# A change to a kernel

A Trainium2 kernel in raw Bass. Each change is traced through the code before it is run; then its result is given, and at the end why.

## The inputs

From the reference program:

~~~python
D_MODEL = 2048
BATCH = 1
SEQ = 1024
DEPTH = 1
DEC_BATCH = 8
DEC_SEQ = 8
PAST_LEN = 1024
PAGE_SIZE = 128
HEAD_DIM = 128
DIL_PAIRS = ((128, 1), (512, 4), (2048, 16))
N_GROUPS_A = len(DIL_PAIRS)
HEADS_PER_GROUP_A = 4
N_QH_A = N_GROUPS_A * HEADS_PER_GROUP_A
N_KVH_A = HEADS_PER_GROUP_A
WIDTH_A = HEADS_PER_GROUP_A * HEAD_DIM
WINDOW_MAX = 2048
N_QH_B = 8
N_KVH_B = 2
WIDTH_B = N_QH_B * HEAD_DIM
N_IDX_HEADS = 4
IDX_DIM = 64
TOPK_MAX = 256
BLOCK = 128
ROPE_THETA = 10000.0
EPS = 1e-6
SPLIT_SIZES = (N_QH_A * HEAD_DIM, N_KVH_A * HEAD_DIM, N_KVH_A * HEAD_DIM, WIDTH_A,
               N_QH_B * HEAD_DIM, N_KVH_B * HEAD_DIM, N_KVH_B * HEAD_DIM, WIDTH_B,
               N_IDX_HEADS * IDX_DIM, IDX_DIM, N_IDX_HEADS, D_MODEL, D_MODEL)
D_IN = sum(SPLIT_SIZES)
kernel_name = 'hybrid_dilated_dsa_gated_decode_step'
_drawn_inputs = setup_inputs
def setup_inputs(seed: int = 0) -> dict:
    key = jax.random.key(seed)
    ks = jax.random.split(key, 20)
    n_pages = PAST_LEN // PAGE_SIZE
    n_pool = (5 * DEC_BATCH * n_pages + 3) // 4
    win_buf = min(WINDOW_MAX, PAST_LEN)
    def nrm(k, shape, s=1.0):
        return s * jax.random.normal(k, shape, jnp.float32)
    page_table = jax.random.permutation(ks[7], n_pool)[: DEC_BATCH * n_pages].reshape(DEC_BATCH, n_pages).astype(jnp.int32)
    return {
        'x_prompt': nrm(ks[0], (BATCH, SEQ, D_MODEL)),
        'x_sample': nrm(ks[1], (DEC_BATCH, DEC_SEQ, D_MODEL)),
        'cache_win_k': nrm(ks[2], (DEPTH, DEC_BATCH, win_buf, N_KVH_A, HEAD_DIM)),
        'cache_win_v': nrm(ks[3], (DEPTH, DEC_BATCH, win_buf, N_KVH_A, HEAD_DIM)),
        'cache_k': nrm(ks[4], (DEPTH, n_pool, PAGE_SIZE, N_KVH_B, HEAD_DIM)),
        'cache_v': nrm(ks[5], (DEPTH, n_pool, PAGE_SIZE, N_KVH_B, HEAD_DIM)),
        'cache_idx_k': nrm(ks[6], (DEPTH, n_pool, PAGE_SIZE, IDX_DIM)),
        'page_table': page_table,
        'c_prompt': nrm(ks[8], (BATCH, D_MODEL)),
        'c_sample': nrm(ks[9], (DEC_BATCH, D_MODEL)),
        'g_norm': 1.0 + nrm(ks[10], (DEPTH, D_MODEL), 0.02),
        'w_ada': nrm(ks[11], (DEPTH, D_MODEL, 3 * D_MODEL), D_MODEL ** -0.5),
        'b_ada': nrm(ks[12], (DEPTH, 3 * D_MODEL), 0.02),
        'w_in': nrm(ks[13], (DEPTH, D_MODEL, D_IN), D_MODEL ** -0.5),
        'w_pa': nrm(ks[14], (DEPTH, WIDTH_A, D_MODEL), WIDTH_A ** -0.5),
        'w_pb': nrm(ks[15], (DEPTH, WIDTH_B, D_MODEL), WIDTH_B ** -0.5),
        'w_out': nrm(ks[16], (DEPTH, D_MODEL, D_MODEL), D_MODEL ** -0.5),
        'g_final': 1.0 + nrm(ks[17], (D_MODEL,), 0.02),
    }
def setup_inputs(seed=0):
    import zlib
    import numpy as np
    out = dict(_drawn_inputs(seed))
    spreads = {}
    factors = {'g_norm': 3.166, 'g_final': 2.826}
    for name, (base, spread) in spreads.items():
        noise = np.random.default_rng([zlib.crc32(name.encode()), seed]).standard_normal(out[name].shape)
        drawn = base * np.exp(spread * noise) if base else spread * noise
        out[name] = __import__('jax').numpy.asarray(drawn.astype(out[name].dtype))
    for name, factor in factors.items():
        out[name] = (out[name] * factor).astype(out[name].dtype)
    return out
~~~

## The kernel

This version passes the check below. Parts that the changes do not touch are left out, as marked.

~~~python
from contextlib import ExitStack
import numpy as np
import concourse.bass as bass
from concourse import mybir
F32 = mybir.dt.float32
F32R = mybir.dt.float32r
BF16 = mybir.dt.bfloat16
I32 = mybir.dt.int32
ALU = mybir.AluOpType
ACT = mybir.ActivationFunctionType
AX = mybir.AxisListType.X
P = 128
D = 2048
KT = D // P
SEQ = 1024
NB, NT = 8, 8
SMP = NB * NT
TOK = SEQ + SMP
QT = SEQ // P
TT = QT + 1
PAST = 1024
PAGES = PAST // P
POOL_PAGES = 80
HD = 128
HA, HB, KVB, GRP = 4, 8, 2, 3
IH, ID = 4, 64
# ... lines 27 to 31 left out
CHUNKS = ((0, 384), (384, 736), (736, 1088))
# ... lines 33 to 37 left out
N_IDX = 3
N_MAIN = 44
# ... lines 40 to 45 left out
ADA_C = 256
# ... lines 47 to 52 left out
        half = dim // 2
# ... lines 54 to 98 left out
def need(eng, sem, value):
    if not (isinstance(value, int) and value <= 0):
        eng.wait_ge(sem, value)
def decode_step(nc, ins, outs, scr):
    ctx = ExitStack()
    with ctx:
        base = (nc.sbuf_base + 63) // 64 * 64
        def at(name, shape, dt, off):
            return nc.alloc_sbuf_tensor_at(name, shape, dt, offset=base + off)
        def sem(name):
            return ctx.enter_context(nc.semaphore(name))
        banks = ctx.enter_context(nc.psum_tensor("banks", [P, 8, 512], F32))
        ident = at("ident", [P, P], F32, 0)
# ... lines 112 to 120 left out
        H_HI, H_LO = 4352, 4352 + KT * TOK * 4
        h_hi = at("h_hi", [P, KT, TOK], F32R, H_HI)
        h_lo = at("h_lo", [P, KT, TOK], F32R, H_LO)
        xn_t = at("xn_t", [P, KT, TOK], F32, H_LO)
        W0 = H_LO + KT * TOK * 4
        w_hi = at("w_hi", [P, 2, KT, P], F32R, W0)
        w_lo = at("w_lo", [P, 2, KT, P], F32R, W0 + 16384)
        w_raw = at("w_raw", [P, KT, P], F32, W0 + 32768)
        rot_cos = at("rot_cos", [P, TOK], F32, W0 + 40960)
        rot_sin = at("rot_sin", [P, TOK], F32, W0 + 45312)
        col = at("col", [P, 2, TOK], F32, W0 + 49664)
        rot_a = at("rot_a", [P, 2, 384], F32, W0 + 58368)
        rot_b = at("rot_b", [P, 2, 384], F32, W0 + 61440)
        gate_w = at("gate_w", [P, KT, P], F32, W0 + 40960)
        c_late = at("c_late", [P, KT, 32], F32, W0 + 58368)
        gate_r = at("gate_r", [P, P], F32, W0 + 60416)
        fold_late = at("fold_late", [P, 9], F32, W0 + 60928)
        work = at("work", [P, TOK], F32, W0 + 64512)
        best8 = at("best8", [P, 8], F32, W0 + 68864)
        pages_g = [at(f"pages_g{g}", [P, PAGES // 2, NB, ID], F32, W0 + 8192 + 16384 * g) for g in range(2)]
# ... lines 141 to 149 stand in the diff
        qi_t = at("qi_t", [P, 2, TOK], F32, W0 + 49664)
        ki_two = at("ki_two", [P, TOK], F32, W0 + 64512)
        pages_n = at("pages_n", [1, NB * PAGES], I32, 4064)
        x_in = [at(f"x_in{i}", [P, D], F32, off) for i, off in enumerate((W0, W0 + 8192, W0 + 24576))]
        x_sq = at("x_sq", [P, D], F32, W0 + 16384)
        c_rows = at("c_rows", [9, D], F32, W0 + 24576)
        c_silu = at("c_silu", [9, D], F32, W0 + 32768)
        bada_r = at("bada_r", [48, P], F32, W0 + 40960)
        gn_r = at("gn_r", [KT, P], F32, W0 + 41472)
        c_pad = at("c_pad", [P, KT, 32], F32, W0 + 67136)
        ada_w = [at(f"ada_w{i}", [P, KT, ADA_C], F32, off) for i, off in
                 enumerate((W0 + 49664, H_HI + 36864, H_HI + 53248, W0 + 32768))]
        ADA_AT = lambda n: 3 if n % 3 == 1 and n >= 10 else n % 3
        w_aside = at("w_aside", [P, KT, P], F32, W0 + 40960)
        mod_r = at("mod_r", [P, ADA_C], F32, W0 + 66048)
        fold = at("fold", [P, 9], F32, W0 + 67072)
# ... lines 166 to 191 left out
        w_lo_set = sem("w_lo_set")
        chunk_done = sem("chunk_done")
        chunk_free = sem("chunk_free")
        rot_ready = sem("rot_ready")
        rot_set = sem("rot_set")
        idx_landed = sem("idx_landed")
        idx_copies = sem("idx_copies")
        idx_pages = sem("idx_pages")
        idx_zeroed = sem("idx_zeroed")
        wi_turned = sem("wi_turned")
        idx_turned = sem("idx_turned")
        ki_stored = sem("ki_stored")
        idx_copied = sem("idx_copied")
        idx_pair_set = sem("idx_pair_set")
        own_set = sem("own_set")
        score_done = sem("score_done")
        relu_set = sem("relu_set")
        acc_step = sem("acc_step")
        acc_set = sem("acc_set")
        acc_stored = [sem(f"acc_stored{i}") for i in range(2)]
# ... lines 212 to 217 left out
        w_in = ins["w_in"][0]
        w_ada = ins["w_ada"][0]
        def load_tile(sp, t, src, width=P):
            need(sp, w_lo_set, t)
            sp.dma_start(w_raw[:, :, 0:width], src.rearrange("(k p) n -> p k n", p=P)).then_inc(w_landed, 16)
        def raw_of(t):
            return {1: w_aside, N_IDX: w_first}.get(t, w_raw) if isinstance(t, int) else w_raw
        def split_hi(act, t, par, width=P):
# ... lines 226 to 231 left out
            nc.scalar.copy(w_hi[:, par, :, 0:width], raw[:, :, 0:width]).then_inc(w_hi_set, 1)
        def split_lo(dve, t, par, width=P):
            raw = raw_of(t)
            dve.wait_ge(w_hi_set, t + 1)
            nc.vector.tensor_tensor(w_lo[:, par, :, 0:width], raw[:, :, 0:width], w_hi[:, par, :, 0:width],
                                    ALU.subtract).then_inc(w_lo_set, 1)
        def products(pe, t, par, width=P):
            pe.wait_ge(w_lo_set, t + 1)
            for c, (a, b) in enumerate(CHUNKS):
                need(pe, chunk_free, 3 * t + c - 2)
                for k in range(KT):
                    dst = banks[0:width, c, 0:b - a]
                    nc.tensor.matmul(dst, w_hi[:, par, k, 0:width], h_hi[:, k, a:b], start=(k == 0), stop=False)
                    nc.tensor.matmul(dst, w_hi[:, par, k, 0:width], h_lo[:, k, a:b], start=False, stop=False)
                    mm = nc.tensor.matmul(dst, w_lo[:, par, k, 0:width], h_hi[:, k, a:b], start=False,
                                          stop=(k == KT - 1))
                mm.then_inc(chunk_done, 1)
        IDX_BANKS = ((0, 1, 2), (4, 5, 6), (3, 0, 1))
        def first_products(pe, t, part):
            pe.wait_ge(w_lo_set, t + 1)
            for k in part:
                pe.wait_ge(lo_set, k + 1)
                for c, (a, b) in enumerate(CHUNKS):
                    dst = banks[:, IDX_BANKS[t][c], 0:b - a]
                    nc.tensor.matmul(dst, w_hi[:, t, k, :], h_hi[:, k, a:b], start=(k == 0), stop=False)
                    nc.tensor.matmul(dst, w_hi[:, t, k, :], h_lo[:, k, a:b], start=False, stop=False)
# ... lines 258 to 275 stand in the diff
                n, s, bank = b - a, (t + c) % 2, IDX_BANKS[t][c]
                need(dve, rot_set, 3 * t + c - 1)
                dve.wait_ge(chunk_done, 3 * t + c + 1)
                if t == 2:
                    nc.vector.tensor_copy(wi_r[rows:rows + IH, a:b], banks[rows:rows + IH, bank, 0:n])
                for q in range(0, rows, half):
                    o = q + half if q // half % 2 == 0 else q - half
                    nc.vector.tensor_tensor(rot_b[o:o + half, s, 0:n], banks[q:q + half, bank, 0:n],
                                            rot_sin[q:q + half, a:b], ALU.mult)
                nc.vector.tensor_tensor(rot_a[0:rows, s, 0:n], banks[0:rows, bank, 0:n], rot_cos[0:rows, a:b],
                                        ALU.mult).then_inc(chunk_free, 1)
                dve.wait_ge(chunk_free, 3 * t + c + 1)
                if t == 2:
                    nc.vector.tensor_tensor(ki_two[rows:2 * rows, a:b], rot_a[0:rows, s, 0:n], rot_b[0:rows, s, 0:n], ALU.add)
                dst = ki_two if t == 2 else qi_t[:, t, :]
                nc.vector.tensor_tensor(dst[0:rows, a:b], rot_a[0:rows, s, 0:n], rot_b[0:rows, s, 0:n],
                                        ALU.add).then_inc(rot_set, 1)
        def last_products(pe, t, par, b0, part):
            for x in part:
                k = LAST_ORDER[x]
                for c, (a, b) in enumerate(CHUNKS):
                    if x == 0 and b0 == 0:
                        pe.wait_ge(chunk_free, 3 * t + c - 2)
# ... lines 299 to 302 left out
                    if x == KT - 1:
                        mm.then_inc(chunk_done, 1)
            return mm
        def leave_act(act, t, par, earlier, func, b0=0):
            need(act, col_stored[par], 16 * earlier)
            for c, (a, b) in enumerate(CHUNKS):
                act.wait_ge(chunk_done, 3 * t + c + 1)
                act.wait_ge(chunk_free, 3 * t + c)
                nc.scalar.activation(col[:, par, a:b], banks[:, b0 + c, 0:b - a], func).then_inc(chunk_free, 1)
        def leave_rotated(dve, t, par, earlier, rotated, half, rows=P, plain=0, between=None,
                          classes=False):
            need(dve, col_stored[par], 16 * earlier)
            for c, (a, b) in enumerate(CHUNKS):
                n, s = b - a, (par + c) % 2
                need(dve, rot_set, rotated + c - 1)
                dve.wait_ge(chunk_done, 3 * t + c + 1)
# ... lines 319 to 325 left out
                nc.vector.tensor_tensor(rot_a[0:rows, s, 0:n], banks[0:rows, c, 0:n], rot_cos[0:rows, a:b],
                                        ALU.mult).then_inc(chunk_free, 1)
                dve.wait_ge(chunk_free, 3 * t + c + 1)
# ... lines 329 to 340 left out
                add.then_inc(rot_set, 1)
# ... lines 342 to 353 left out
        IDX_SRC = [(w_in[:, COL_QI:COL_QI + P], P), (w_in[:, COL_QI + P:COL_QI + 2 * P], P),
                   (w_in[:, COL_KI:COL_KI + ID + IH], ID + IH)]
        T_QC = T_QA + HA
        RUNS = [(T_QA, 2, "rot", False), (T_QC, 4, "rot", True), (T_KA, 2, "rot", False), (T_VA, 2, ACT.Copy, False),
                (T_ZA, 2, ACT.Silu, False), (T_QB, 4, "rot", True), (T_KB, 1, "rot", False), (T_VB, 1, ACT.Copy, False),
                (T_ZB, 4, ACT.Silu, True), *[(T_G + 8 * n, 4, ACT.Sigmoid, True) for n in range(4)]]
        ROT_ALL = 3 * N_IDX + sum(6 * run[1] for run in RUNS if run[2] == "rot")
        ROUNDS = TOPK // 8 // 8
        LAST_ORDER = (*range(0, 6), *range(12, 15), *range(6, 12), 15)
# ... lines 363 to 369 stand in the diff
        HIDDEN = 4 * TT
        A0 = H_HI
        k_t = at("k_t", [P, HA + KVB, TOK], F32, A0)
        VW = (HA + KVB) * HD
        v_tok = at("v_tok", [P, TT, VW], F32, A0 + 26112)
        q_tile = [at(f"q_tile{i}", [P, HA + HB, P], F32, A0 + off) for i, off in enumerate((53760, 76288))]
        o_tok = [at(f"o_tok{i}", [P, (HA + HB) * HD], F32, A0 + off) for i, off in enumerate((64000, 86528))]
        o_t = [at(f"o_t{i}", [P, HA + HB, P], F32, A0 + off) for i, off in enumerate((70144, 120320))]
        keep_f = at("keep_f", [P, SEQ], F32, A0 + 92672)
        p_small = [at(f"p_small{i}", [P, 4 * P], F32, A0 + 96768 + 2048 * i) for i in range(3)]
        p_big = [at(f"p_big{i}", [P, SEQ], F32, A0 + off) for i, off in enumerate((102912, 82432, 196992))]
        p_t = at("p_t", [P, 2, SEQ], F32, A0 + 112128)
        mask_b = at("mask_b", [P, 4 * P], BF16, A0 + 126464)
        keep_b = at("keep_b", [P, 2, SEQ], BF16, A0 + 130304)
# ... lines 384 to 387 left out
        v_t = at("v_t", [P, HA + KVB, TOK], F32, H_LO)
# ... lines 389 to 466 left out
        C_TURN = lambda m: 5 if m % 2 and m >= NC // 4 else T_BANK
        C_OUT = (7, 2)
        V_STEPS = range(C_LAG, C_LAG + CLS)
        V_BANK = (1, 5)
# ... lines 471 to 499 left out
        def flat(bank, rows, width):
            return banks[0:rows, bank:bank + (width + 511) // 512, :].rearrange("p b n -> p (b n)")[:, 0:width]
        def columns_stored(eng):
            eng.wait_ge(col_stored[0], 16 * ((N_PROJ - N_IDX) // 2))
            eng.wait_ge(col_stored[1], 16 * ((N_PROJ - N_IDX) // 2))
        def store_keys_values(sp, part):
            sp.wait_ge(kv_act, 2 * TT)
            sp.wait_ge(kv_dve, 3 * TT)
            for src, cols, big, small in ((k_tok, (0, 512), "win_k_prompt", "win_k_sample"),
# ... lines 509 to 515 left out
                sp.dma_start(flat_rows(outs[small]), src[0:SMP, QT, a:b]).then_inc(kv_stored, 16)
# ... lines 517 to 529 left out
        def sp_attention(sp):
# ... lines 531 to 557 left out
            for x, (a, b) in enumerate(KV_PARTS):
                sp.dma_start(kiT[:, a:b], proj[2, 0:ID, a:b]).then_inc(kv_landed[x], 16)
            sp.wait_ge(ada_folded, ADA_N + ADA_G)
            sp.dma_start(mask_f[:], ins["mask_p"]).then_inc(small_in, 16)
            sp.wait_ge(w_lo_set, N_PROJ)
# ... lines 563 to 566 left out
            sp.wait_ge(mask_stored, 16 * len(PICKS))
# ... lines 568 to 579 left out
            def load_keep(i):
                sp.dma_start(keep_f[:, 0:(i + 1) * P], scr["keep"][i - 2][:, 0:(i + 1) * P]).then_inc(keep_landed, 16)
            for i in range(QT):
                need(sp, s_done, PER * (i - 1))
                if i == 1:
                    sp.wait_ge(kv_turned, TT)
# ... lines 586 to 604 left out
            sp.wait_ge(s_done, PER * (QT - 1))
            sp.wait_ge(att_stored[0], 16 * QT // 2)
# ... lines 607 to 609 left out
        def act_attention(act):
            nc.scalar.activation(ssum[:, 15:16], epst[:], ACT.Exp)
            def turned_a(t):
                rows = ROWS_OF(t)
                act.wait_ge(kv_turned, t + 1)
                nc.scalar.copy(k_tok[0:rows, t, 0:HA * HD], banks[0:rows, turned_bank(t, 0), :]).then_inc(kv_act, 1)
                nc.scalar.copy(v_tok[0:rows, t, 0:HA * HD], banks[0:rows, turned_bank(t, 1), :]).then_inc(kv_act, 1)
            for t in range(LATE):
                turned_a(t)
            def queries_hi(x):
# ... lines 620 to 622 left out
                nc.scalar.copy(q_hi[:, x % 2], raw).then_inc(q_hi_set, 1)
            def class_weights_out(m):
# ... lines 625 to 628 left out
                nc.scalar.copy(p_t[:, m % 2, 0:n], banks[:, C_TURN(m), 0:n]).then_inc(class_t_out, 1)
            for y in range(NC):
# ... lines 631 to 634 left out
                if y == 2:
                    columns_stored(act)
                    act.wait_ge(mask_stored, 16 * len(PICKS))
# ... lines 638 to 649 left out
                if y in V_STEPS:
                    z = 2 * (y - C_LAG) + 1
                    act.wait_ge(class_v_turned, CLASS_V0 + z + 1)
                    nc.scalar.copy(v_class[z // CLS][:, z % CLS, :], banks[:, V_BANK[z % 2], :]).then_inc(class_v_act, 1)
            for n in range(NJ + LAG):
# ... lines 655 to 659 left out
                if n in K_HI_STEPS:
                    part = K_PART(K_HI_STEPS[n])
                    act.wait_ge(class_pv, CLASS_PV0 + NC)
                    nc.scalar.copy(k_hi[:, :, part], k_t[:, HA:, part]).then_inc(k_hi_set, 1)
                if 0 <= m < NJ and blocks_of(m) <= 4:
# ... lines 665 to 669 left out
                    nc.scalar.copy(p_t[:, m % 2, 0:w], banks[:, t_bank(m, 0), 0:w]).then_inc(t_act, 1)
# ... lines 671 to 693 left out
        def pool_attention(pool):
# ... lines 695 to 736 left out
            for n in range(NJ):
# ... lines 738 to 740 left out
                if n in K_LO_STEPS:
                    part = K_PART(K_LO_STEPS[n])
                    pool.wait_ge(k_hi_set, list(K_LO_STEPS).index(n) + 1)
# ... lines 744 to 758 left out
        def dve_attention(dve):
            def turned_b(t):
# ... lines 761 to 764 left out
                nc.vector.tensor_copy(ki_tok[0:rows, t, :], banks[0:rows, turned_bank(t, 3), 0:ID]).then_inc(kv_dve, 1)
# ... lines 766 to 803 left out
            for n in range(last_step):
# ... lines 805 to 843 left out
                if 0 <= m < NJ:
# ... lines 845 to 848 left out
                    c0 = (h if kind == "A" else HA + h) * HD
# ... lines 850 to 860 left out
        def pe_attention(pe):
            pe.wait_ge(chunk_free, 3 * (N_PROJ - 1))
# ... lines 863 to 872 left out
            for t in range(LATE):
                if t == 1:
                    pe.wait_ge(chunk_free, 3 * N_PROJ)
# ... lines 876 to 881 left out
                if t == 0:
                    pe.wait_ge(chunk_free, 3 * (N_PROJ - 1) + 1)
# ... lines 884 to 902 left out
            def turn_class(z):
# ... lines 904 to 908 left out
                for h in range(HA):
                    tr = nc.tensor.transpose(banks[:, V_BANK[z % 2], h * P:(h + 1) * P],
                                             by_class(v_t[:, h, 0:SEQ])[:, z % CLS, cols], ident[:])
                tr.then_inc(class_v_turned, 1)
# ... lines 913 to 926 left out
            def class_turn_weights(m):
# ... lines 928 to 930 left out
                for b in range(CLASS_JOBS[m][0] + 1):
                    tr = nc.tensor.transpose(banks[:, C_TURN(m), b * P:(b + 1) * P], p_small[m % 3][:, b * P:(b + 1) * P], ident[:])
                tr.then_inc(class_turned, 1)
# ... lines 934 to 946 left out
            def scores(n, outputs):
# ... lines 948 to 957 left out
                if kind == "B" and i >= SPLIT:
                    x, u, kv, width = n // 3, n % 3 - 1, h // (HB // KVB), (i + 1) * P
# ... lines 960 to 992 left out
            def turn_weights(n, half):
# ... lines 994 to 1002 left out
                for b in range(4 * half, min(4 * half + 4, blocks_of(n))):
                    tr = nc.tensor.transpose(banks[:, t_bank(n, half), b % 4 * P:(b % 4 + 1) * P],
                                             p_of(n)[:, b * P:(b + 1) * P], ident[:])
                tr.then_inc(t_done, 1)
            def values(n):
# ... lines 1008 to 1015 left out
                c0 = h * HD if kind == "A" else (HA + h // (HB // KVB)) * HD
# ... lines 1017 to 1021 left out
            def turn_outputs(x):
# ... lines 1023 to 1026 left out
                for y, m in enumerate((a, HA + 2 * a, HA + 2 * a + 1)):
                    tr = nc.tensor.transpose(banks[:, ot_bank(x), (y + 1) * P:(y + 2) * P],
                                             o_tok[i % 2][:, m * P:(m + 1) * P], ident[:])
                tr.then_inc(ot_done, 1)
            for y in range(NC):
                if y == C_LAG:
                    pe.wait_ge(kv_act, 2 * TT)
                    pe.wait_ge(kv_dve, 3 * TT)
# ... lines 1035 to 1138 left out
        KEY_BANK = (6, 7, 4, 5, 6, 7, 6, 7, 0, 1)
# ... lines 1140 to 1149 left out
        def load_rows(sp, b, par, win, pool, landed, win_free=0, pages_free=0):
# ... lines 1151 to 1172 left out
        def sp_sample_early(sp):
# ... lines 1174 to 1176 left out
            sp.dma_start(mask_sf[:], ins["mask_s"]).then_inc(smp_landed, 16)
            sp.dma_start(rep_f[:], ins["rep"]).then_inc(smp_landed, 16)
# ... lines 1179 to 1184 left out
            sp.dma_start(same[:], ins["same"]).then_inc(smp_landed, 16)
# ... lines 1186 to 1189 left out
        def sp_sample(sp):
            for b in range(2, NB):
                load_keys(sp, b, b % 2)
            sp.wait_ge(att_stored[0], 16 * QT // 2)
            sp.wait_ge(att_stored[1], 16 * QT // 2)
# ... lines 1195 to 1202 left out
        def pool_sample(pool):
            pool.wait_ge(pv_done, NJ)
            nc.gpsimd.memset(qa_own[:], 0.0).then_inc(smp_cast, 1)
            nc.gpsimd.tensor_copy(k_s[:], k_t[:, :, SEQ:TOK]).then_inc(smp_cast, 1)
# ... lines 1207 to 1229 left out
        def act_sample(act):
            def keys_out(s, groups):
                for j in groups:
                    act.wait_ge(st_done, s * KU + (j + 1))
                    nc.scalar.copy(kp_t[:, j * 512:(j + 1) * 512], banks[:, KEY_BANK[j], :]).then_inc(kp_act, 1)
            keys_out(0, BY_ACT)
            def body(b, par, half, last):
# ... lines 1237 to 1250 left out
                nc.scalar.copy(pb_t[0:SMP, PAGES, :], banks[0:SMP, 4, 0:SMP]).then_inc(pb_out, 1)
# ... lines 1252 to 1318 left out
        def pe_sample(pe):
            def turn_keys(s, par, groups):
                for j in groups:
# ... lines 1322 to 1329 left out
                    for q in range(4):
# ... lines 1331 to 1336 left out
                        tr = nc.tensor.transpose(banks[:, KEY_BANK[j], q * P:(q + 1) * P], src, ident[:])
                    tr.then_inc(st_done, 1)
# ... lines 1339 to 1343 left out
            def turn_outputs(bank):
                nc.tensor.transpose(banks[:, bank, 0:P], oa_row[:], ident[:])
                nc.tensor.transpose(banks[:, bank, P:P + SMP], ob_row[:], ident[0:SMP, 0:SMP]).then_inc(so_turned, 1)
            def strips():
                return (0, 512, 0), (512, 1024, 1), (1024, NK, 2)
            def body(b, par, half, last):
# ... lines 1350 to 1353 left out
                for a, z, bank in ((0, 512, 0), (512, NKA, 1), (NKA, NKA + SMP, 1)):
                    c0 = a - 512 * bank
# ... lines 1356 to 1361 left out
                for a, z, bank in ((0, 512, 0), (512, NKA, 1), (NKA, NKA + SMP, 1)):
                    c0 = a - 512 * bank
# ... lines 1364 to 1390 left out
                for c in range(TA + 1):
                    n = min(P, NKA + SMP - c * P)
                    tr = nc.tensor.matmul(banks[0:n, 6, c * 32:(c + 1) * 32], pa_s[:, c * P:c * P + n], same[:, 0:32],
                                          start=True, stop=True)
                tr.then_inc(pa_turned, 1)
# ... lines 1396 to 1419 left out
                for c in range(PAGES + 1):
                    for kv in range(KVB):
                        c0 = (HA + kv) * HD
# ... lines 1423 to 1432 left out
        WN = [b - a for a, b in COLS]
# ... lines 1434 to 1512 left out
        def lower_o(dve, ch, g):
            dve.wait_ge(o_hi_set, 3 * ch + g + 1)
            ks, n = slice(4 * g, 4 * g + 4), WN[ch]
            nc.vector.tensor_tensor(o_lo[:, ks, 0:n], o_raw[:, ks, 0:n], o_hi[:, ks, 0:n], ALU.subtract)\
                .then_inc(o_lo_set, 1)
        def higher_o(act, ch, g):
            act.wait_ge(og_set, 3 * ch + g + 1)
            ks, n = slice(4 * g, 4 * g + 4), WN[ch]
            nc.scalar.copy(o_hi[:, ks, 0:n], o_raw[:, ks, 0:n]).then_inc(o_hi_set, 1)
# ... lines 1522 to 1530 left out
        def sp_merge(sp):
            sp.wait_ge(so_done, NB - 1)
            sp.wait_ge(prep_set, 6 * NB)
            for ch, (a, b) in enumerate(COLS):
# ... lines 1535 to 1563 left out
                if ch == 0:
                    sp.wait_ge(gate_copied, 2)
                    sp.dma_start(scr["resid"][0:9, :], gate_nat[:]).then_inc(gate_moved, 16)
# ... lines 1567 to 1574 left out
                if whole < 3:
                    sp.dma_start(y_row[0:SMP, 2, :], x_tiles[QT][0]).then_inc(rows_moved, 16)
# ... lines 1577 to 1592 left out
            for place, j in enumerate(ORDER[OUT]):
                t = TILES[OUT][j]
                for a, b in ((0, BY_SCALAR), (BY_SCALAR, D)):
                    if a:
                        sp.wait_ge(y_norm, TT - 3 + place + 1)
# ... lines 1598 to 1621 left out
        def act_merge(act):
            def split(s, u, q, ks):
# ... lines 1624 to 1627 left out
                nc.scalar.copy(u_hi[u % 2][:, 0:ks, :], u_raw[:, u, 0:ks, :]).then_inc(u_hi_set, 1)
            def upper(ch, c):
                act.wait_ge(m_set, c + (KT * ch + 1))
                nc.scalar.copy(m_hi[:, bass.ds(c, 1), 0:WN[ch]], m_raw[:, bass.ds(c, 1), 0:WN[ch]]).then_inc(m_hi_set, 1)
# ... lines 1632 to 1678 left out
            def scaled(j):
                t = TILES[OUT][j]
                act.wait_ge(y_rstd, OUT + ORDER[OUT].index(j) + 1)
# ... lines 1682 to 1870 left out
        def pe_merge(pe, turn_outputs):
# ... lines 1872 to 1880 left out
            def turn_gates(x):
                if x:
                    pe.wait_ge(gate_copied, x)
                for k in range(KT // 2):
                    tr = nc.tensor.transpose(banks[0:9, 4 + k // 4, k % 4 * P:(k % 4 + 1) * P],
                                             mod_t[:, 2 * KT + x * (KT // 2) + k, :], ident[:])
                tr.then_inc(gate_turned, 1)
# ... lines 1888 to 1953 left out
        def own_queries(act):
            act.wait_ge(idx_zeroed, 1)
            act.wait_ge(rot_set, 6)
            for h in range(IH):
                src = qi_t[ID * (h % 2):ID * (h % 2) + ID, h // 2, SEQ:TOK].rearrange(
                    "p (j b t) -> p j b t", b=2, t=NT)
                for b in range(2):
                    last = nc.scalar.copy(qi_own[ID * b:ID * b + ID, h, :, b * NT:(b + 1) * NT], src[:, :, b, :])
            last.then_inc(own_set, 1)
        def index_scores(dve):
# ... lines 1964 to 1976 stand in the diff
                out = acc[j % 2][:, 0:width]
                for h in range(IH):
                    dve.wait_ge(relu_set, n + 1)
                    need(dve, acc_step, n)
                    if h == 0:
                        nc.vector.tensor_scalar(out, relu_s[:, n % 2, 0:width], wi_tok[:, t, h:h + 1], None,
                                                ALU.mult).then_inc(acc_step, 1)
                    else:
                        nc.vector.scalar_tensor_tensor(out=out, in0=relu_s[:, n % 2, 0:width],
                                                       scalar=wi_tok[:, t, h:h + 1], in1=out, op0=ALU.mult,
                                                       op1=ALU.add).then_inc(acc_step, 1)
                    n += 1
# ... lines 1989 to 1994 stand in the diff
            sp.dma_start(c_rows[0:8, :], ins["c_sample"]).then_inc(small_in, 16)
            sp.dma_start(c_rows[8:9, :], ins["c_prompt"]).then_inc(small_in, 16)
            sp.dma_start(bada_r[:], ins["b_ada"][0].rearrange("(k p) -> k p", p=P)).then_inc(small_in, 16)
            sp.dma_start(gn_r[:], ins["g_norm"][0].rearrange("(k p) -> k p", p=P)).then_inc(small_in, 16)
            sp.dma_start(pages_n[:], ins["page_table"].rearrange("(o b) n -> o (b n)", o=1)).then_inc(small_in, 16)
            sp.dma_start(x_in[0][0:SMP, :], x_tiles[QT][0]).then_inc(x_landed[0], 16)
            def load_x(s):
# ... lines 2002 to 2005 left out
            def load_ada(n):
                need(sp, ada_used, n - 2)
                if n == 10:
                    sp.wait_ge(w_lo_set, 2)
                c0 = n % 2 * D + n // 2 * ADA_C
                sp.dma_start(ada_w[ADA_AT(n)][:], w_ada[:, c0:c0 + ADA_C].rearrange("(k p) n -> p k n", p=P))\
# ... lines 2012 to 2015 left out
            for s in range(3, TT):
# ... lines 2017 to 2019 left out
                if s == 5:
                    sp.wait_ge(c_turned, 1)
                    load_tile(sp, 0, *IDX_SRC[0])
                if s == 7:
                    sp.dma_start(w_aside[:], IDX_SRC[1][0].rearrange("(k p) n -> p k n", p=P)).then_inc(w_aside_landed, 16)
            for n in range(4, ADA_N):
                load_ada(n)
            sp.wait_ge(ada_used, 14)
            load_tile(sp, 2, *IDX_SRC[2])
# ... lines 2029 to 2035 stand in the diff
            for g in range(2):
                sp.dma_start(pages_g[g][:].rearrange("p c b d -> p (c b) d"),
                             scr["pages"][g * NB * PAGES // 2:(g + 1) * NB * PAGES // 2].rearrange("n p d -> p n d"))\
# ... lines 2039 to 2049 stand in the diff
            with sp.Fori(0, N_GATE // 2) as i:
                load_tile(sp, 2 * i + T_G, w_in[:, bass.ds(i * (2 * P) + COL_G, P)])
                sp.wait_ge(rot_set, ROT_ALL)
                sp.wait_ge(ada_used, i + ADA_N)
                sp.dma_start(gate_w[:], w_ada[:, bass.ds(i * P + 2 * D, P)].rearrange("(k p) n -> p k n", p=P))\
                    .then_inc(gate_w_landed, 16)
                load_tile(sp, 2 * i + (T_G + 1), w_in[:, bass.ds(i * (2 * P) + (COL_G + P), P)])
            sp_attention(sp)
        @block.gpsimd
        def _(pool):
            nc.gpsimd.memset(ident[:], 0.0).then_inc(ident_set, 1)
            pool.wait_ge(ident_set, 1)
            nc.gpsimd.affine_select(out=ident[:], in_=ident[:], compare_op=ALU.not_equal, fill=1.0, base=0,
                                    pattern=[[-1, P]], channel_multiplier=1).then_inc(ident_set, 1)
            nc.gpsimd.memset(epst[:], EPS).then_inc(ident_set, 1)
            pool.wait_ge(ident_set, 3)
            nc.gpsimd.tensor_copy(identb[:], ident[:]).then_inc(ident_set, 1)
            pool.wait_ge(small_in, 80)
            for b in range(NB):
                with pool.Fori(0, PAGES) as j:
                    page = pool.value_load(pages_n[0:1, bass.ds(j + b * PAGES, 1)], min_val=0,
                                           max_val=POOL_PAGES - 1)
                    pool.dma_start(scr["pages"][bass.ds(j * NB + b, 1)][0],
# ... lines 2073 to 2081 stand in the diff
            for first, pairs, how, pick in RUNS:
                if pick:
                    if picks:
                        pool.wait_ge(mask_picked, 2 * picks)
                        pool.dma_start(scr["keep"][picks - 1], work[:]).then_inc(mask_stored, 16)
                        pool.wait_ge(mask_stored, 16 * picks)
                    else:
                        pool.wait_ge(acc_stored[0], 16 * 4)
                        pool.wait_ge(acc_stored[1], 16 * 3)
                    pool.dma_start(work[:], scr["score"][picks]).then_inc(work_landed, 16)
                    picks += 1
                with pool.Fori(0, pairs) as i:
                    for u in range(2):
                        par = (first + u) % 2
                        if how == "rot":
                            pool.wait_ge(rot_set, 6 * i + (rotated + 3 * (u + 1)))
                        else:
                            pool.wait_ge(chunk_free, 6 * i + 3 * (first + u + 1))
                        pool.dma_start(scr["proj"][bass.ds(2 * i + (first + u), 1)][0], col[:, par, :])\
# ... lines 2101 to 2104 left out
            pool.dma_start(scr["keep"][picks - 1], work[:]).then_inc(mask_stored, 16)
            pool_attention(pool)
        @block.scalar
        def _(act):
# ... lines 2109 to 2123 left out
            def modulation_rows(n):
                act.wait_ge(ada_used, n + 1)
                need(act, ada_folded, n)
                nc.scalar.copy(mod_r[:], banks[:, 3, 0:ADA_C]).then_inc(mod_r_set, 1)
            def high_rows(ks):
                for k in ks:
                    act.wait_ge(h_set, k + 1)
                    nc.scalar.copy(h_hi[:, k, :], xn_t[:, k, :]).then_inc(hi_set, 1)
# ... lines 2132 to 2139 left out
            turned_rows(TT - 1)
# ... lines 2141 to 2144 left out
            split_hi(act, 1, 1)
            modulation_rows(6)
            high_rows((4, 5))
            modulation_rows(7)
            for n in range(8, ADA_N, 2):
                modulation_rows(n)
                high_rows((n - 2, n - 1))
                modulation_rows(n + 1)
            high_rows((14, 15))
            split_hi(act, 2, 0, IDX_SRC[2][1])
            own_queries(act)
            for n in range(NB // 2 * PAGES // 4):
                act.wait_ge(idx_turned, n + 1)
# ... lines 2158 to 2173 stand in the diff
                nc.scalar.copy(gate_r[:], banks[:, 6, 0:P]).then_inc(mod_r_set, 1)
            for first, pairs, how, pick in RUNS:
                last = first + 2 * pairs == N_PROJ
                with act.Fori(0, pairs - last) as i:
                    for u in range(2):
                        t, par = 2 * i + (first + u), (first + u) % 2
                        split_hi(act, t + 1, 1 - par)
                        if how == ACT.Sigmoid and u == 1:
                            gate_rows(i + (first - T_G) // 2)
                        if how != "rot":
                            leave_act(act, t, par, i + (first + u - N_IDX) // 2, how)
            split_hi(act, N_PROJ - 1, (N_PROJ - 1) % 2)
            gate_rows(ADA_G - 1)
            leave_act(act, N_PROJ - 2, N_PROJ % 2, (N_PROJ - N_IDX) // 2 - 1, ACT.Sigmoid)
            leave_act(act, N_PROJ - 1, (N_PROJ - 1) % 2, (N_PROJ - N_IDX) // 2 - 1, ACT.Sigmoid, 3)
            act_attention(act)
        @block.vector
        def _(dve):
# ... lines 2192 to 2215 left out
            def modulation(n):
                dve.wait_ge(ada_folded, 2 * n + 2)
                ks = slice(2 * n, 2 * n + 2)
# ... lines 2219 to 2264 left out
            dve.wait_ge(w_lo_set, 3)
            nc.vector.memset(qi_own[:], 0.0).then_inc(idx_zeroed, 1)
# ... lines 2267 to 2271 left out
            dve.wait_ge(acc_stored[0], 16 * 4)
# ... lines 2273 to 2311 left out
        def _(pe):
# ... lines 2313 to 2318 left out
            nc.tensor.transpose(banks[:, 0, 160:208], bada_r[:], ident[0:48, 0:48]).then_inc(c_turned, 1)
            def turn_rows(s):
# ... lines 2321 to 2323 left out
                for q in range(4):
                    for k in range(4 * q, 4 * q + 4):
                        tr = nc.tensor.transpose(banks[:, X_BANK[q], (k % 4) * P:(k % 4) * P + rows],
                                                 x_in[s % 3][0:rows, k * P:(k + 1) * P], ident[0:rows, 0:rows])
                    tr.then_inc(x_turned_bank, 1)
# ... lines 2329 to 2366 left out
                conditions(2 * m + 4)
                first_products(pe, 1, (2 * m, 2 * m + 1))
                folds(2 * m + 4)
            conditions(15)
            folds(15)
            first_products(pe, 0, (12, 13))
            first_products(pe, 1, (12, 13))
# ... lines 2374 to 2388 stand in the diff
                nc.tensor.transpose(banks[:, 5, t * IH:(t + 1) * IH], wi_r[four, t * P:(t + 1) * P], ident[four, four])
            for j in range(NB // 2):
                tr = nc.tensor.matmul(banks[32 * j:32 * j + 16, 5, QT * IH:TT * IH],
                                      wi_r[four, SEQ + 16 * j:SEQ + 16 * j + 16], ident[four, four],
                                      start=True, stop=True)
            tr.then_inc(wi_turned, 1)
            pe.wait_ge(idx_pair_set, 1)
# ... lines 2396 to 2430 stand in the diff
            with pe.Fori(0, N_GATE // 2 - 1) as i:
                products(pe, 2 * i + T_G, T_G % 2)
                pe.wait_ge(gate_w_landed, i * 16 + 16)
                pe.wait_ge(mod_r_set, i + ADA_N)
                conditioned(banks[:, 6], c_late, gate_w, P).then_inc(ada_used, 1)
                products(pe, 2 * i + (T_G + 1), (T_G + 1) % 2)
                pe.wait_ge(mod_r_set, i + (ADA_N + 1))
                folded(banks[:, 7, bass.ds(i * 9, 9)], gate_r, fold_late, P).then_inc(ada_folded, 1)
            t0, t1 = N_PROJ - 2, N_PROJ - 1
            pe.wait_ge(w_lo_set, t0 + 1)
# ... lines 2441 to 2444 left out
            pe.wait_ge(w_lo_set, t1 + 1)
# ... lines 2446 to 2466 left out
def kernel(**inputs):
# ... lines 2468 to 2472 left out
    arrays, ins, outs = {}, {}, {}
    given = {name: _np.ascontiguousarray(inputs[name]) for name in _INS}
    given.update(shape_tables())
    for name, a in given.items():
        arrays[f"in_{name}"] = a
        ins[name] = nc.dram_tensor(f"in_{name}", a.shape, _mybir.dt.from_np(a.dtype), kind="ExternalInput").ap()
    for name, shape in _OUTS:
        outs[name] = nc.dram_tensor(f"out_{name}", shape, _mybir.dt.float32, kind="ExternalOutput").ap()
    scr = {name: nc.dram_tensor(f"scratch_{name}", shape, _mybir.dt.float32, kind="Internal").ap()
# ... lines 2482 to 2485 left out
~~~

## The check

Each version is built for the chip and then run in the instruction-level simulator with its race detector on. The run must end, and the outputs must be finite and agree with the reference within bounds. A version can fail by a data race, a semaphore race, a deadlock, NaN or inf, wrong values, a read of memory that it has not written, or a refusal by the build. The simulator fills memory that was never written with NaN and refuses most reads of bytes that still belong to an earlier tile.

## Change 1, to the kernel above

~~~diff
--- before.py
+++ after.py
@@ -141,9 +141,9 @@
         past_t = [at(f"past_t{g}", [P, NB // 4, PAST], F32, W0 + 16384 * g) for g in range(2)]
         w_first = at("w_first", [P, KT, P], F32, W0 + 24576)
         wi_r = at("wi_r", [P, TOK], F32, W0 + 32768)
-        acc = [at(f"acc{i}", [P, TOK], F32, off) for i, off in enumerate((W0 + 58368, W0 + 32768))]
-        wi_tok = at("wi_tok", [P, TT, IH], F32, W0 + 37120)
-        diag = at("diag", [P, P], F32, W0 + 37280)
+        acc = [at(f"acc{i}", [P, TOK], F32, off) for i, off in enumerate((W0 + 58368, W0))]
+        wi_tok = at("wi_tok", [P, TT, IH], F32, W0 + 62720)
+        diag = at("diag", [P, P], F32, W0 + 62912)
         mask_i = at("mask_i", [P, SMP], F32, W0 + 37792)
         qi_own = at("qi_own", [P, IH, NB // 2, 32], F32, W0 + 38400)
         relu_s = at("relu_s", [P, 2, TOK], F32, W0 + 40960)
@@ -258,18 +258,41 @@
                     mm = nc.tensor.matmul(dst, w_lo[:, t, k, :], h_hi[:, k, a:b], start=False, stop=(k == KT - 1))
                     if k == KT - 1:
                         mm.then_inc(chunk_done, 1)
+        def turn_pages(pe, n):
+            need(pe, idx_copied, n - 1)
+            for q in range(4):
+                tr = nc.tensor.transpose(
+                    banks[:, 6 + n % 2, q * P:(q + 1) * P],
+                    pages_g[n % 2][:, q, 2 * (n // 2):2 * (n // 2) + 2, :].rearrange("p b d -> p (b d)"), ident[:])
+            tr.then_inc(idx_turned, 1)
+        TURN_AT = {4: 0, 6: 1, 8: 2, 10: 3, 12: 4, 14: 5}
         def third_products(pe):
             t, width = 2, ID + IH
             pe.wait_ge(w_lo_set, t + 1)
             for c, (a, b) in enumerate(CHUNKS):
                 need(pe, chunk_free, c)
                 for k in range(KT):
+                    if c == 2 and k in TURN_AT:
+                        if TURN_AT[k] == 0:
+                            pe.wait_ge(idx_pages, 32)
+                            pe.wait_ge(chunk_free, 6)
+                        turn_pages(pe, TURN_AT[k])
                     dst = banks[0:width, IDX_BANKS[t][c], 0:b - a]
                     nc.tensor.matmul(dst, w_hi[:, 0, k, 0:width], h_hi[:, k, a:b], start=(k == 0), stop=False)
                     nc.tensor.matmul(dst, w_hi[:, 0, k, 0:width], h_lo[:, k, a:b], start=False, stop=False)
                     mm = nc.tensor.matmul(dst, w_lo[:, 0, k, 0:width], h_hi[:, k, a:b], start=False,
                                           stop=(k == KT - 1))
                 mm.then_inc(chunk_done, 1)
+        def early_products(pe, c, ks):
+            t, par = N_IDX, N_IDX % 2
+            a, b = CHUNKS[c]
+            for k in ks:
+                dst = banks[:, c, 0:b - a]
+                nc.tensor.matmul(dst, w_hi[:, par, k, :], h_hi[:, k, a:b], start=(k == 0), stop=False)
+                nc.tensor.matmul(dst, w_hi[:, par, k, :], h_lo[:, k, a:b], start=False, stop=False)
+                mm = nc.tensor.matmul(dst, w_lo[:, par, k, :], h_hi[:, k, a:b], start=False, stop=(k == KT - 1))
+                if k == KT - 1:
+                    mm.then_inc(chunk_done, 1)
         def leave_index(dve, t):
             rows, half = min(IDX_SRC[t][1], P) // ID * ID, ID // 2
             for c, (a, b) in enumerate(CHUNKS):
@@ -363,7 +386,9 @@
         PICKS = [*range(2, QT), QT]
         ROWS_OF = lambda t: SMP if t == QT else P
         WIDTH_OF = lambda t: TOK if t == QT else (t + 1) * P
-        pick_bank = lambda n: 3 * (n % 2) if PICKS[n // IH] == QT else 2 * (n % 4)
+        SCORED = [QT, *range(2, QT)]
+        FILL = {3: 2, 4: 3, 5: 3, 6: 4, 7: 4}
+        score_bank = lambda n: 3 * (n % 2) if n < IH else 2 + 2 * (n % 3)
         X_ROWS = lambda s: SMP if s == 0 else P
         X_COLS = lambda s: slice(SEQ, TOK) if s == 0 else slice((s - 1) * P, s * P)
         X_BANK = (4, 5, 6, 2)
@@ -1964,13 +1989,12 @@
             dve.wait_ge(wi_turned, 1)
             nc.vector.tensor_copy(wi_tok[:], banks[:, 5, 0:TT * IH].rearrange("p (t h) -> p t h", h=IH))\
                 .then_inc(idx_pair_set, 1)
-            dve.wait_ge(idx_landed, 2 * 16)
             dve.wait_ge(idx_pair_set, 1)
             n = 0
-            for j, t in enumerate(PICKS):
+            for j, t in enumerate(SCORED):
                 width = WIDTH_OF(t)
                 need(dve, acc_stored[j % 2], 16 * (j // 2))
-                if t == QT:
+                if j == 1:
                     split_lo(dve, N_IDX, N_IDX % 2)
                 if width < TOK:
                     nc.vector.memset(acc[j % 2][:, width:TOK], -BIG)
@@ -1989,6 +2013,8 @@
                 own = mask_i if t == QT else diag
                 tail = acc[j % 2][:, width - ROWS_OF(t):width]
                 dve.wait_ge(acc_step, n)
+                if j == 0:
+                    dve.wait_ge(idx_landed, 2 * 16)
                 nc.vector.tensor_tensor(tail, tail, own[:], ALU.add).then_inc(acc_set, 1)
         @block.sync
         def _(sp):
@@ -2029,7 +2055,6 @@
             sp.dma_start(rot_cos[:], ins["rot"][2]).then_inc(rot_ready, 16)
             sp.dma_start(rot_sin[:], ins["rot"][3]).then_inc(rot_ready, 16)
             sp.wait_ge(w_lo_set, N_IDX)
-            sp.dma_start(diag[:], ins["mask_p"][:, P:2 * P]).then_inc(idx_landed, 16)
             sp.dma_start(mask_i[:], ins["mask_i"]).then_inc(idx_landed, 16)
             sp.wait_ge(chunk_done, 6)
             sp.wait_ge(idx_copies, 16 * NB * PAGES)
@@ -2039,11 +2064,13 @@
                     .then_inc(idx_pages, 16)
             sp.wait_ge(idx_turned, 8)
             sp.dma_start(w_first[:], w_in[:, 0:P].rearrange("(k p) n -> p k n", p=P)).then_inc(w_landed, 16)
+            sp.wait_ge(rot_set, 3 * N_IDX)
+            sp.dma_start(diag[:], ins["mask_p"][:, P:2 * P]).then_inc(idx_landed, 16)
+            sp.wait_ge(acc_set, 1)
+            load_tile(sp, N_IDX + 1, w_in[:, P:2 * P])
             sp.wait_ge(acc_set, len(PICKS))
             sp.dma_start(rot_cos[:], ins["rot"][0]).then_inc(rot_ready, 16)
             sp.dma_start(rot_sin[:], ins["rot"][1]).then_inc(rot_ready, 16)
-            sp.wait_ge(acc_stored[1], 16 * 3)
-            load_tile(sp, N_IDX + 1, w_in[:, P:2 * P])
             with sp.Fori(1, N_MAIN // 2) as i:
                 for u in range(2):
                     load_tile(sp, 2 * i + (N_IDX + u), w_in[:, bass.ds(i * (2 * P) + u * P, P)])
@@ -2073,9 +2100,9 @@
                                    ins["cache_idx_k"][0, bass.ds(page, 1)][0]).then_inc(idx_copies, 16)
             pool.wait_ge(rot_set, 3 * N_IDX)
             pool.dma_start(scr["proj"][2, 0:ID, :], ki_two[0:ID, :]).then_inc(ki_stored, 16)
-            for j, t in enumerate(PICKS):
+            for j, t in enumerate(SCORED):
                 pool.wait_ge(acc_set, j + 1)
-                pool.dma_start(scr["score"][j], acc[j % 2][:]).then_inc(acc_stored[j % 2], 16)
+                pool.dma_start(scr["score"][PICKS.index(t)], acc[j % 2][:]).then_inc(acc_stored[j % 2], 16)
             pool.wait_ge(ki_stored, 16)
             rotated = 3 * N_IDX
             picks = 0
@@ -2158,16 +2185,17 @@
                 nc.scalar.copy(past_t[n // 4][:, n // 2 % 2, n % 2 * 512:(n % 2 + 1) * 512], banks[:, 6 + n % 2, :])\
                     .then_inc(idx_copied, 1)
             n = 0
-            for t in PICKS:
+            for j, t in enumerate(SCORED):
                 width = WIDTH_OF(t)
-                if t == QT:
+                if j == 1:
                     split_hi(act, N_IDX, N_IDX % 2)
                 for h in range(IH):
                     act.wait_ge(score_done, n + 1)
                     need(act, acc_step, n - 1)
-                    nc.scalar.activation(relu_s[:, n % 2, 0:width], flat(pick_bank(n), P, width),
+                    nc.scalar.activation(relu_s[:, n % 2, 0:width], flat(score_bank(n), P, width),
                                          ACT.Relu, scale=IH ** -0.5 * ID ** -0.5).then_inc(relu_set, 1)
                     n += 1
+            act.wait_ge(acc_stored[1], 16 * 3)
             def gate_rows(g):
                 act.wait_ge(ada_used, g + (ADA_N + 1))
                 act.wait_ge(ada_folded, g + ADA_N)
@@ -2374,15 +2402,8 @@
             first_products(pe, 0, (14, 15))
             first_products(pe, 1, (14, 15))
             third_products(pe)
-            pe.wait_ge(idx_pages, 32)
-            pe.wait_ge(chunk_free, 6)
-            for n in range(NB // 2 * PAGES // 4):
-                need(pe, idx_copied, n - 1)
-                for q in range(4):
-                    tr = nc.tensor.transpose(
-                        banks[:, 6 + n % 2, q * P:(q + 1) * P],
-                        pages_g[n % 2][:, q, 2 * (n // 2):2 * (n // 2) + 2, :].rearrange("p b d -> p (b d)"), ident[:])
-                tr.then_inc(idx_turned, 1)
+            turn_pages(pe, 6)
+            turn_pages(pe, 7)
             pe.wait_ge(rot_set, 3 * N_IDX)
             four = slice(ID, ID + IH)
             for t in range(QT):
@@ -2396,35 +2417,44 @@
             pe.wait_ge(own_set, 1)
             pe.wait_ge(idx_copied, 8)
             n = 0
-            for t in PICKS[:-1]:
+            for h in range(IH):
+                need(pe, relu_set, n - 1)
+                half = slice(ID * (h % 2), ID * (h % 2) + ID)
+                for a in range(0, PAST, 512):
+                    for j in range(NB // 2):
+                        nc.tensor.matmul(banks[32 * j:32 * j + 32, score_bank(n) + a // 512, :], qi_own[:, h, j, :],
+                                         past_t[j // 2][:, j % 2, a:a + 512], start=True, stop=True)
+                for j in range(NB // 2):
+                    c0 = SEQ + 16 * j
+                    mm = nc.tensor.matmul(banks[32 * j:32 * j + 16, score_bank(n) + 2, 0:SMP],
+                                          qi_t[half, h // 2, c0:c0 + 16], ki_two[half, SEQ:TOK], start=True, stop=True)
+                mm.then_inc(score_done, 1)
+                n += 1
+            early = 0
+            for t in SCORED[1:]:
                 width = WIDTH_OF(t)
                 for h0 in range(0, IH, 2):
-                    need(pe, relu_set, n - 2)
+                    pe.wait_ge(relu_set, n if n == IH else n - 1)
                     for a in range(0, width, 512):
                         b = min(a + 512, width)
                         for h in (h0, h0 + 1):
                             half = slice(ID * (h % 2), ID * (h % 2) + ID)
-                            mm = nc.tensor.matmul(banks[:, pick_bank(n + h % 2) + a // 512, 0:b - a],
+                            mm = nc.tensor.matmul(banks[:, score_bank(n + h % 2) + a // 512, 0:b - a],
                                                   qi_t[half, h // 2, t * P:(t + 1) * P], ki_two[half, a:b],
                                                   start=True, stop=True)
                             if b == width:
                                 mm.then_inc(score_done, 1)
                     n += 2
-            for h in range(IH):
-                need(pe, relu_set, n - (h > 0))
-                half = slice(ID * (h % 2), ID * (h % 2) + ID)
-                for a in range(0, PAST, 512):
-                    for j in range(NB // 2):
-                        nc.tensor.matmul(banks[32 * j:32 * j + 32, pick_bank(n) + a // 512, :], qi_own[:, h, j, :],
-                                         past_t[j // 2][:, j % 2, a:a + 512], start=True, stop=True)
-                for j in range(NB // 2):
-                    c0 = SEQ + 16 * j
-                    mm = nc.tensor.matmul(banks[32 * j:32 * j + 16, pick_bank(n) + 2, 0:SMP], qi_t[half, h // 2, c0:c0 + 16],
-                                          ki_two[half, SEQ:TOK], start=True, stop=True)
-                mm.then_inc(score_done, 1)
-                n += 1
-            pe.wait_ge(relu_set, n - 1)
-            with pe.Fori(0, N_MAIN // 2) as i:
+                    if t in FILL:
+                        if early == 0:
+                            pe.wait_ge(w_lo_set, N_IDX + 1)
+                        for x in range(early, early + FILL[t]):
+                            early_products(pe, x // KT, (x % KT,))
+                        early += FILL[t]
+            pe.wait_ge(relu_set, n)
+            early_products(pe, 2, range(KT))
+            products(pe, N_IDX + 1, (N_IDX + 1) % 2)
+            with pe.Fori(1, N_MAIN // 2) as i:
                 for u in range(2):
                     products(pe, 2 * i + (N_IDX + u), (N_IDX + u) % 2)
             pe.wait_ge(c_copied, 6)
~~~

### Trace

1. The hunks in order.
 - Addresses: `acc[1]` moves to W0+0; `wi_tok` to W0+62720; `diag` to W0+62912.
 - New helpers `turn_pages` (banks 6, 7; `idx_copied`, `idx_turned`), `TURN_AT` inside `third_products`, and `early_products` (tile 3, banks 0 to 2, `chunk_done`).
 - `SCORED`, `FILL` and `score_bank` replace `pick_bank`.
 - Vector: order is `SCORED`, the `idx_landed` wait moves to the end of j=0, and `split_lo` of tile 3 runs at j=1.
 - Sync: `diag` loads after `rot_set` 9, and tile 4 loads after `acc_set` 1.
 - Pool: stores go by `PICKS.index(t)`.
 - Scalar: `split_hi` of tile 3 at j=1, `score_bank`, and a wait on `acc_stored[1]` 48 afterwards.
 - Tensor: the block of eight page turns shrinks to n=6 and 7 after `third_products`; sample scores come first; early products fill gaps; main tiles 3 and 4 leave the loop.

2. Moved addresses. `acc[0]` covers 58368..62720, `wi_tok` is 144 bytes at 62720..62864, and `diag` is 512 bytes at 62912..63424. All lie below `work` at 64512. They overlap `rot_b` (61440..64512). `wi_tok` is written by vector after `wi_turned`, which follows `pe.wait_ge(rot_set, 3 * N_IDX)`. `diag` is loaded after `sp.wait_ge(rot_set, 3 * N_IDX)`. The index rotation's last `rot_b` read is the add that raises `rot_set` to 9, so both writes are ordered.

3. `acc[1]` at W0..4352 lies on `past_t[0]` (W0..8192) and on `w_hi` parity 0. Its first write is at j=1. By then vector has waited `acc_step` 4, which needs `relu_set` 4 and `score_done` 4, so the sample matmuls over `past_t` are finished. Tile 4's `split_hi` writes `w_hi` parity 0 after `act.wait_ge(acc_stored[1], 16 * 3)`. j=1, 3, 5 give exactly three stores, 48. That closes it.

4. Page turns inside `third_products`. Do their source and banks hold? At c=2, k=4, tensor waits `idx_pages` 32 and `chunk_free` 6. Sync issues those loads after `chunk_done` 6, `w_lo_set` 3 and the copies, none of which needs `chunk_done` 9, so no cycle forms. Banks 6 and 7 differ from chunk 2's bank 1, and bank 6's tile 1 use has been freed by `chunk_free` 6.

5. Where do the turned pages go? Scalar runs `act.wait_ge(idx_turned, n + 1)` then `nc.scalar.copy(past_t[n // 4][:, n // 2 % 2, n % 2 * 512:(n % 2 + 1) * 512], ...)`. `past_t[0]` starts at W0, as does `w_hi`. One k of `w_hi` parity 0 is 128·4 = 512 bytes, so a 2048-byte copy covers four k.
 - n=0: bytes 0..2048, k 0..3 of `w_hi[:, 0]`, turned before k=4.
 - n=1: bytes 2048..4096, k 4..7, turned before k=6.
 - n=2: bytes 4096..6144, k 8..11, turned before k=8.
 - n=3: bytes 6144..8192, k 12..15, turned before k=10.
 - n=4: `past_t[1]` is W0+16384, which is `w_lo` parity 0, k 0..3, turned before k=12.
 - n=5: `w_lo` k 4..7, turned before k=14.

6. Are the overwritten weights still needed? Chunk 2 reads `w_hi[:, 0, k, 0:width]` twice and `w_lo[:, 0, k, 0:width]` once for every k. For n=0, 4 and 5 the covered k are past. For n=1, the matmuls of k=6 and 7 come after the turn that increments `idx_turned` to 2, and the copy overwrites their stationary operand. For n=2, all of k=8..11 are unread; for n=3, all of k=12..15.

7. Does anything else hold scalar back? Before the copies it runs `split_hi(act, 2, 0, ...)` and `own_queries`, whose waits are `idx_zeroed` 1 and `rot_set` 6. `idx_zeroed` is raised by vector's memset behind `w_lo_set` 3, and `rot_set` 6 belongs to tiles 0 and 1. Neither depends on chunk 2 of tile 2, which is what raises `chunk_done` to 9. The copy loop is whole between its wait and its copy. From tensor's side `need(pe, idx_copied, n - 1)` makes n=2 wait for copy 0 and n=3 for copy 1; it never holds a copy behind a later matmul. Worse, reaching k=10 forces copy 1 to be complete but says nothing of its order with k=6 and 7.

8. Could tensor order save it? The Trainium skill's overview says the engines run in parallel and synchronise only through semaphores. The removed form raised every `idx_turned` after all of `third_products`, and program order of matmuls put the weight reads first. The new form increments before the reads of k=6..15, so that protection is gone. Scalar's write and tensor's read of the same SBUF bytes have no edge between them.

9. Score banks. n<4 alternates 0..2 and 3..5; later n uses 2..3, 4..5 or 6..7. At n=4 tensor waits `relu_set` 4. At n=6 it waits 5, covering n=4, the previous user of n=7's banks; n=6 takes the banks of n=3 modulo three, free already. `FILL` sums to 16, but each key is one t and the call sits after the h0 loop, so this is 16 k, all of chunk 0 in bank 0.

10. The last step's count raises a question: is chunk 1 ever made? If the `if t in FILL` block is at the level of `for h0`, as `width` is, it runs once per t and chunk 1 would be missing. The printed indent is twenty spaces, one level inside `for h0`, beside `n += 2`. It therefore runs twice per t, giving 32 steps, x 0..31, banks 0 and 1. Step 9's total is corrected to 32, and chunk 2 follows in bank 2 after `relu_set` n. Counts of `chunk_done` agree.

11. Tile 4's load into `w_raw` (W0+32768..40960) covers `wi_r`, `mask_i` and `qi_own`. `acc_set` 1 follows the last reads of all three, so it closes.

12. Forecast. The address moves, bank rotation and counts close. The fault is steps 5 to 7: scalar's page copies n=1, 2 and 3 write `w_hi` parity 0 at k 4..15 while tensor's chunk 2 matmuls still have to read k 6..15. The missing order exists on every schedule, so the race detector should report it. Wrong index keys would be the consequence, ranked behind it.

Verdict before the run: it fails with a data race (chance of passing: 4 in 100).

### Result

The version failed with a data race.

~~~text
RaceCondition: Single-core race (core 0)
WRITE(past_t0_78) without proper synchronization with prior op READ(w_hi_62) which is PE instruction #862, but this WRITE is only synchronized with PE instructions through #860.
Prior Instruction I-11664 :  PE Matmult out=[dt.float32@banks_set+512:[[4096, 68], [1, 352]]] in=[dt.float32r@h_lo_60_set+7264:[[17408, 128], [1, 352]], dt.float32r@w_hi_62_set+768:[[4096, 128], [1, 68]]] start_tensor_calc=False stop_tensor_calc=False tile_size=(128, 128) tile_position=(0, 0) 
Current Instruction I-4406 : ACT TensorCopy wait:S[idx_turned]>=2 out=[dt.float32@past_t0_78_set+512:[[2048, 128], [1, 512]]] in=[dt.float32@banks_set+3584:[[4096, 128], [1, 512]]]  update:S[idx_copied]++1
~~~

## Trying a fix

Steps 5 to 7 found it. The WRITE is scalar's copy n=1 (`idx_turned` at least 2) at `past_t0` element 512, byte 2048; the READ, #862, is chunk 2's k=6 at `w_hi` element 768. Copies 2 and 3 slip alike. Each turn must follow its covered weights.

~~~diff
--- before.py
+++ after.py
@@ -266,5 +266,5 @@
                     pages_g[n % 2][:, q, 2 * (n // 2):2 * (n // 2) + 2, :].rearrange("p b d -> p (b d)"), ident[:])
             tr.then_inc(idx_turned, 1)
-        TURN_AT = {4: 0, 6: 1, 8: 2, 10: 3, 12: 4, 14: 5}
+        TURN_AT = {4: 0, 8: 1, 12: 2}
         def third_products(pe):
             t, width = 2, ID + IH
@@ -2403,6 +2403,6 @@
             first_products(pe, 1, (14, 15))
             third_products(pe)
-            turn_pages(pe, 6)
-            turn_pages(pe, 7)
+            for n in range(3, 8):
+                turn_pages(pe, n)
             pe.wait_ge(rot_set, 3 * N_IDX)
             four = slice(ID, ID + IH)
~~~

Copies 0, 1 and 2 now start behind the reads of k 0..3, 4..7 and 8..11, and turns 3 to 7 follow every weight read. The count stays eight, in order, so the waits on `idx_turned` and `idx_copied` still match, and three turns remain inside chunk 2. The remaining risk is a later fault in the moved loads, score banks or early products; those orders recount cleanly. Chance of passing: 87 in 100.

The patched version passed the check.

The pass confirms that the order was missing and that the whole patched version runs clean in the simulator; it was not run on a chip. The patch cures the fault and gives up turns 3 to 5 inside chunk 2. A scalar wait on `chunk_done` 9 before the copies would order them too, but turn 2 waits for `idx_copied` 1 inside that chunk, so the back-wait and the banks would have to change with it.

## Why change 1 failed

The rule is the Trainium skill's overview: engines run in parallel and only semaphores order them. Before the change all turns were issued after `third_products(pe)`, so each `idx_turned` increment stood behind every weight read.

A chip would be harmed by the failing version. Turn 5 stands before k=14 and waits for `idx_copied` 4, so copy n=3 has by then overwritten k 12..15. The two `w_hi` matmuls of k=14 and of k=15 therefore multiply by page keys on every schedule (not run).

The trace in hindsight. Steps 5 to 7 decided it. Step 8 names the order that the old placement gave.

Step 9 is false in "the call sits after the h0 loop, so this is 16 k"; `if t in FILL` stands inside that loop, giving 2·16 = 32. Step 10 corrects it. Step 9 is also wrong that n=6 "takes the banks of n=3 modulo three": n=3 is a sample head in banks 3..5, and n=6 takes bank 2, last held by n=2. The wait for `relu_set` 4 at n=4 had freed it, so its conclusion stands.

Step 7 considered the `idx_copied` back-wait at turns 2 and 3 only (k=8 and k=10) and missed that the one at turn 5 makes the damage to k=14 and 15 certain.

The first result stopped at the first race. The patched version's pass bears out, as a whole and in the simulator, what steps 3, 9 and 11 say of the `acc[1]` move, the bank rotation and the early tile 4 load.

To carry over. When a producer's work is interleaved into a loop that still reads an operand, map each released write to the aliased bytes and compare with the indices read after the increment. An overlap is a race unless another wait of the writer stands behind those reads, or a back-wait of the reader puts that write before them, and they then read the overwritten bytes. Then check whether a back-wait forces that write to finish before those reads.
